# A change to a kernel

A Trainium2 kernel in Tile. Each change is traced through the code before it is run; then its result is given, and at the end why.

## The inputs

From the reference program:

~~~python
D_MODEL = 1024
BATCH = 1
SEQ = 1024
DEPTH = 1
DEC_BATCH = 8
DEC_SEQ = 4
PAST_LEN = 8192
PAGE_SIZE = 128
GM_WIDTH = D_MODEL
GM_GROUPS = 8
GM_GROUP_DIM = GM_WIDTH // GM_GROUPS
GM_CHUNK = 128
DN_HEADS = 8
DN_HEAD_DIM = D_MODEL // DN_HEADS
DN_WIDTH = DN_HEADS * DN_HEAD_DIM
DN_CONV = 4
DN_CHUNK = 64
D_FF = 2816
IN_COLS = 2 * GM_WIDTH + 4 * DN_WIDTH + 2 * DN_HEADS + 2 * D_MODEL
ALPHA = (2.0 * DEPTH) ** 0.25
BETA_INIT = (8.0 * DEPTH) ** -0.25
LN_EPS = 1e-5
RMS_EPS = 1e-6
kernel_name = 'hybrid_gmlp_gdn_macaron_deepnorm_step'
_first_inputs = setup_inputs
_narrow_inputs = setup_inputs
~~~

The reference program's inputs, by name, type and shape:

~~~text
x_prompt: float32 [1, 1024, 1024]
x_sample: float32 [8, 4, 1024]
state_conv: float32 [1, 8, 3, 3072]
state_ssm: float32 [1, 8, 8, 128, 128]
ffn1_w_up: float32 [1, 1024, 5632]
ffn1_w_down: float32 [1, 2816, 1024]
ln1_g: float32 [1, 1024]
ln1_b: float32 [1, 1024]
w_in: float32 [1, 1024, 8208]
b_in: float32 [1, 8208]
gm_v_g: float32 [1, 1024]
gm_v_b: float32 [1, 1024]
gm_w_s: float32 [1, 8, 128, 128]
gm_b_s: float32 [1, 8, 128]
dn_conv_w: float32 [1, 4, 3072]
dn_a_log: float32 [1, 8]
dn_dt_bias: float32 [1, 8]
dn_norm_w: float32 [1, 128]
w_branch_a: float32 [1, 1024, 1024]
w_branch_b: float32 [1, 1024, 1024]
w_out: float32 [1, 1024, 1024]
ln2_g: float32 [1, 1024]
ln2_b: float32 [1, 1024]
ffn2_w_up: float32 [1, 1024, 5632]
ffn2_w_down: float32 [1, 2816, 1024]
ln3_g: float32 [1, 1024]
ln3_b: float32 [1, 1024]
~~~

## The kernel

This version passes the check below. Parts that the changes do not touch are left out, as marked.

~~~python
import math
from collections import deque
from contextlib import ExitStack
import numpy as np
import concourse.bacc as bacc
import concourse.bass as bass
import concourse.tile as tile
from concourse import mybir
from concourse.bass_utils import run_bass_kernel_spmd
F32 = mybir.dt.float32
F32R = mybir.dt.float32r
I32 = mybir.dt.int32
AF = mybir.ActivationFunctionType
ALU = mybir.AluOpType
AX = mybir.AxisListType
PSUM = bass.MemoryType.PSUM
DRAM = bass.MemoryType.DRAM
P = 128
NT = 1056
NP = 1024
C = 352
NC = 3
KT = 8
NFF = 22
# ... lines 25 to 33 stand in the diff
PLN = 0
PB = 48
PCW = PB + 64
# ... lines 37 to 51 left out
    same = s // 4 == t // 4
# ... lines 53 to 63 left out
def pack(inp):
# ... lines 65 to 91 left out
    sc = a["state_conv"][0]
    sc = np.concatenate([sc[:, :, 1024:2048], sc[:, :, :1024], sc[:, :, 2048:]], 2)
# ... lines 94 to 100 left out
def unpack(r):
# ... lines 102 to 106 left out
    sp = np.asarray(r["sp"]).transpose(1, 0, 2).reshape(1, 1, 8, P, P)
# ... lines 108 to 114 left out
        self.end = 0.0
# ... lines 116 to 137 left out
class Act:
# ... lines 139 to 148 left out
    def hi(self, k, c, n=1):
        return self.tile("h", c)[:, k * C:(k + n) * C]
    def lo(self, k, c, n=1):
        return self.tile("l", c)[:, k * C:(k + n) * C]
class Stream:
# ... lines 154 to 164 left out
    def split_to(self, n):
        k, nc = self.k, self.k.nc
        while self.ns < min(n, len(self.specs)):
            i = self.ns
            self.load_to(i + 1)
            k.cur = k.pet
            _, w, sc = self.specs[i]
            raw = self.raw.pop(i)
            hi = k.row(f"wh{i}", F32R, w)
            lo = k.row(f"wl{i}", F32R, w)
            if sc == 1.0:
                nc.scalar.copy(hi, raw)
                k.tt(lo, raw, hi.bitcast(F32), ALU.subtract, 2.0)
            else:
                nc.scalar.activation(hi, raw, AF.Copy, scale=sc)
                nc.vector.scalar_tensor_tensor(out=lo, in0=raw, scalar=sc, in1=hi.bitcast(F32), op0=ALU.mult, op1=ALU.subtract)
            self.parts[i] = (hi, lo)
            self.ns += 1
    def get(self, i):
        self.split_to(i + 1)
        return self.parts[i]
class Kern:
    def __init__(self, nc, tc, I, O, scratch=None):
        self.cur = 0.0
        self.nc, self.tc, self.I, self.O = Core(self, nc), tc, I, O
        self.dbg = scratch or {}
        self.pend = []
        self.lanes = {}
# ... lines 193 to 198 stand in the diff
        return self.rows.tile([P, w], dt, name=f"{name}_{self.n}", tag="row")
    def small(self, name, w=C, dt=F32):
        self.n += 1
        return self.smalls.tile([P, w], dt, name=f"{name}_{self.n}", tag="sm")
    def tiny(self, name, w):
        self.n += 1
        return self.tinies.tile([P, w], F32, name=f"{name}_{self.n}", tag="ty")
    def big(self, name, w=4 * NT):
        self.n += 1
        return self.bigs.tile([P, w], F32, name=f"{name}_{self.n}", tag="big")
    def ps(self, name="ps"):
        self.n += 1
        return self.psum.tile([P, 512], F32, name=f"{name}_{self.n}", tag="ps")
# ... lines 212 to 214 left out
        return self.dram.tile(list(shape), F32, name="scr_" + name)
    def const(self, name, shape, dt=F32):
        return self.consts.tile(list(shape), dt, name=name)
    def tt(self, out, in0, in1, op, slack=0.4):
        v, g = self.nc.vector, self.nc.gpsimd
        n = 1
        for d in out.shape[1:]:
            n *= d
        tv, tg = max(v.end, self.cur) + 0.1 + n * 1.04e-3, max(g.end, self.cur) + 0.12 + n * 2.2e-3
        (g if tg < tv + slack else v).tensor_tensor(out=out, in0=in0, in1=in1, op=op)
    def flush(self):
        p, self.pend = self.pend, []
        for f in p:
            self.cur = self.pet
            f()
    def add_bg(self, g, lane=None, delay=0.0):
        if lane is None:
            self.n += 1
            lane = f"lane{self.n}"
        self.lanes.setdefault(lane, deque()).append([g, self.pet + delay])
        return g
    def later(self, delay, f):
        def g():
            f()
            return
            yield
        self.add_bg(g(), None, delay)
    def step(self, lane):
        q = self.lanes[lane]
        e = q[0]
        if e[1] > self.pet:
            return
        self.cur = self.pet
        try:
            d = next(e[0])
            e[1] = max(self.cur, self.pet) + (0.3 if d is None else d)
        except StopIteration:
            q.popleft()
            if q:
                q[0][1] = max(q[0][1], self.pet)
            else:
                del self.lanes[lane]
    def tick(self):
        for lane in list(self.lanes):
# ... lines 259 to 269 stand in the diff
            self.tick()
    def piece(self, mm, evac):
        mm()
        self.flush()
        if evac is not None:
            self.pend.append(evac)
    def pe(self, n, t):
        self.pet += n * t
        self.cur = max(self.cur, self.pet)
    def mm3(self, ps, ui_lhs, rhs, ks, m=P):
# ... lines 280 to 291 left out
    def unit_piece(self, ui, X, c, evac, m=P):
        hi, lo = self.st.get(ui)
        w = hi.shape[1] // KT
        ps = self.ps()
# ... lines 296 to 320 left out
    def ln_gen(self, c, which, emit):
# ... lines 322 to 327 left out
        sq = []
# ... lines 329 to 355 left out
        for i, (o, n) in enumerate(((0, 128), (128, 128), (256, 96))):
# ... lines 357 to 359 left out
        for h in range(2):
            a = self.acc4(h, c)
            v.tensor_tensor(out=a, in0=a, in1=rs[:, :C].unsqueeze(1).to_broadcast([P, 4, C]), op=ALU.mult)
            for s in range(2):
                for f in range(4 * h, 4 * h + 4):
# ... lines 365 to 370 stand in the diff
    DOWNS = [(2 * g, 2 * g + 1) for g in range(9)] + [(18,), (19, 20, 21)]
    def ffn_specs(self, i):
        out = []
        def up(j):
            for kind, o in (("a", 0), ("g", NFF)):
                out.append((self.I[f"wu{i}"][o + j].rearrange("p k c -> p (k c)"), 1024, 1.0, (kind, j)))
        for g, js in enumerate(self.DOWNS):
            for j in js:
# ... lines 379 to 383 left out
    def ffn(self, base, X, wait, last):
        nc = self.nc
        specs = self.specs
        at = {}
# ... lines 388 to 393 left out
        def up(j, c):
            if j not in H:
                H[j] = (self.row(f"hh{j}", F32R), self.row(f"hl{j}", F32R))
            hold = {}
            def ev_a(ps):
                hold["a"] = ps
            def ev_g(pg):
                pa = hold["a"]
# ... lines 402 to 423 left out
        for g, js in enumerate(self.DOWNS):
# ... lines 425 to 457 left out
        for c in range(NC):
            for f in range(KT):
# ... lines 460 to 462 left out
            self.pend.append(lambda c=c: last(c))
        return at["d", 21] + 1
    def mix_specs(self):
        I = self.I
# ... lines 467 to 474 stand in the diff
                out.append((I[kind][j].rearrange("p k c -> p (k c)"), 1024, 1.0, (n, j)))
        for c in range(NC):
            for j in range(8):
                out.append((I["wo"][j].rearrange("p k c -> p (k c)"), 1024, 0.5, ("o", c * 8 + j)))
        return out
    def block(self, keys, X, evac, major=False, wait=None, done=None, start=None):
        st, at = self.st, self.at
        if major:
            st.split_to(at[keys[0]] + 2)
            for c in range(NC):
                if wait:
                    wait(c)
                for i, key in enumerate(keys):
                    if c == 0:
                        st.split_to(at[key] + 2)
                        st.load_to(at[key] + 4)
                        if start:
                            start(key)
                    self.unit_piece(at[key], X, c, lambda ps, key=key, c=c: evac(key, c, ps), 16 if key[0] == "bd" else P)
                if done:
                    self.pend.append(lambda c=c: done(c))
        else:
            for key in keys:
                st.split_to(at[key] + 1)
                st.load_to(at[key] + 3)
                if start:
                    start(key)
                for c in range(NC):
                    self.unit_piece(at[key], X, c, lambda ps, key=key, c=c: evac(key, c, ps))
                    if c == 0:
                        st.split_to(at[key] + 2)
                        st.load_to(at[key] + 4)
    def bias(self, u):
        return self.prm[:, PB + u:PB + u + 1]
    def bd_gen(self, bdf):
        nc, con = self.nc, self.const
# ... lines 511 to 521 left out
        def t3(name):
# ... lines 523 to 526 left out
        xx = t3("xx")
# ... lines 528 to 531 left out
        nc.scalar.activation(ex, ab, AF.Exp, scale=-1.0)
# ... lines 533 to 581 left out
        pt = self.ps("gt")
# ... lines 583 to 585 left out
        gr = self.small("gr", 160)
        v.tensor_copy(gr[0:64, 0:P], pt[0:64, 0:P])
# ... lines 588 to 594 stand in the diff
        pc = self.row(f"pc{un}", F32, NP)
        self.n += 1
        sx = self.tinies.tile([P, 56], F32, name=f"sx{un}_{self.n}", tag="sx", bufs=6).rearrange("p (b x) -> p b x", x=7)
# ... lines 598 to 601 left out
    def conv_evac(self, pc, un, c, ps):
        a, b = self.nc.scalar.activation, self.bias(un)
# ... lines 604 to 625 left out
        nc.scalar.activation(th, acc, AF.Tanh, scale=0.5)
        yield
        nc.vector.scalar_tensor_tensor(out=acc, in0=th, scalar=1.0, in1=acc, op0=ALU.add, op1=ALU.mult)
    def tr8(self, src):
        nc = self.nc
        pa, pb = self.ps("ta"), self.ps("tb")
# ... lines 632 to 635 left out
    def mm8(self, lhs, rhs):
        nc = self.nc
        pa, pb = self.ps("ma"), self.ps("mb")
        for n in range(8):
            nc.tensor.matmul((pa, pb)[n // 4][:, (n % 4) * P:(n % 4 + 1) * P], lhs[:, n * P:(n + 1) * P], rhs[:, n * P:(n + 1) * P],
                             start=True, stop=True)
        self.pe(8, 0.218)
        return pa, pb
    def halves(self, x):
        return x[:, 0:512], x[:, 512:1024]
    def v3(self, x):
        return x.rearrange("p (n j) -> p n j", j=P)
    def bc(self, col, n0=0, n=8):
        return col[:, n0:n0 + n].unsqueeze(2).to_broadcast([P, n, P])
# ... lines 650 to 653 left out
    def k_gen(self, h, pc):
# ... lines 655 to 659 left out
        A = [hb[:, i * 1024:(i + 1) * 1024] for i in range(4)]
# ... lines 661 to 671 left out
        pa, pb = self.tr8(acc)
# ... lines 673 to 676 left out
        kt = A[1]
# ... lines 678 to 681 left out
        pa, pb = self.mm8(acc, acc)
        sp, rk = self.tiny("sp", 8), self.tiny("rk", 8)
# ... lines 684 to 692 left out
        kp = A[3]
# ... lines 694 to 698 left out
    def q_gen(self, h, pc):
# ... lines 700 to 703 left out
        k, gb, e2 = self.row("kr", F32, 1024), self.row("gb", F32, 1024), self.row("e2", F32, 1024)
# ... lines 705 to 708 left out
        pa, pb = self.tr8(acc)
# ... lines 710 to 715 left out
        pa, pb = self.mm8(k, acc)
# ... lines 717 to 737 left out
    def v_gen(self, h, pc):
        nc = self.nc
        acc = self.row(f"v{h}")
        yield from self.conv(pc, 16 + h, acc)
        yield
        pa, pb = self.tr8(acc)
        nc.sync.dma_start(self.scks[:, h, 64:96], acc[:, 1024:1056])
        yield
        vt = self.row("vt", F32, 1024)
        for i, x in enumerate((pa, pb)):
# ... lines 748 to 753 stand in the diff
        while self.kdone < 8:
            yield 1.0
        yield 4.0
        Ab, Tb = self.big("sA", 4096), self.big("sT", 4096)
        for h in range(8):
            for s in range(2):
                p0 = h * 16 + s * 8
                nc.sync.dma_start(Ab[p0:p0 + 8, :].rearrange("n (i j) -> n i j", j=64),
                                  self.scN[h, s * 64:(s + 1) * 64, :, s * 64:(s + 1) * 64].rearrange("i n j -> n i j"))
        nc.gpsimd.memset(Tb, 0.0)
        nc.gpsimd.memset(Tb[:, 0:4096:65], 1.0)
        A, T = Ab.rearrange("p (i j) -> p i j", j=64), Tb.rearrange("p (c j) -> p c j", j=64)
        yield 8.0
        cost = 0.0
        m0, m1 = self.row("sP", F32, 1024), self.row("sQ", F32, 1024)
        def prod(e, i, c0, o, m):
            n, w = min(16, i - c0), i - c0
            x = m[:, o:o + n * w].rearrange("p (c j) -> p c j", j=w)
            e.tensor_tensor(out=x, in0=T[:, c0:c0 + n, c0:i], in1=A[:, i, c0:i].unsqueeze(1).to_broadcast([P, n, w]), op=ALU.mult)
            return c0, n, x
        def fold(i, c0, n, x):
# ... lines 775 to 782 stand in the diff
                fold(i, *b1)
            if v.end > self.pet + 1.5:
                yield -1.0
        for s in range(4):
            nc.scalar.copy(A[:, s * 16:(s + 1) * 16, :], T[:, :, s * 16:(s + 1) * 16].rearrange("p c j -> p j c"))
# ... lines 788 to 791 left out
    def comb_gen(self, h):
        nc = self.nc
        while not self.solved:
            yield 1.0
        tt = self.row(f"tt{h}", F32, 1024)
        t3 = self.v3(tt)
        b4 = self.scT.rearrange("(h s n) (j i) -> h s j n i", s=2, n=8, i=64)
        bn = self.scTn.rearrange("(h s n) (j i) -> h s j n i", s=2, n=8, i=64)
        for s in range(2):
            nc.sync.dma_start(t3[s * 64:(s + 1) * 64, :, s * 64:(s + 1) * 64], b4[h, s])
# ... lines 802 to 816 stand in the diff
        for n in range(8):
            nc.tensor.matmul(px[0:64, n * 64:(n + 1) * 64], tn[0:64, n * 64:(n + 1) * 64], xx[0:64, n * 64:(n + 1) * 64],
                             start=True, stop=True)
        self.pe(8, 0.15)
        yield
        nc.scalar.copy(t3[0:64, :, 64:128], px[0:64].rearrange("p (n j) -> p n j", j=64))
        yield
        nc.vector.tensor_tensor(out=t3, in0=t3, in1=self.bc(self.brk[:, h, :]), op=ALU.mult)
        yield
        nc.sync.dma_start(self.sctt[:, :, h, :].rearrange("n p j -> p n j"), t3)
        self.combed += 1
    def scan_load(self, c):
# ... lines 829 to 878 stand in the diff
        nc.sync.dma_start(self.v3(z), self.scz[:, :, c * P:(c + 1) * P].rearrange("h p t -> p h t"))
        po = self.ps("oa"), self.ps("ob")
        for h in range(8):
            o = po[h // 4][:, (h % 4) * P:(h % 4 + 1) * P]
            sl = slice(h * P, (h + 1) * P)
# ... lines 884 to 891 stand in the diff
        pt = self.ps("pt"), self.ps("pt")
        for h in range(8):
            nc.tensor.transpose(pt[h // 4][:, (h % 4) * P:(h % 4 + 1) * P], on[:, h * P:(h + 1) * P], self.ident)
        self.pe(8, 0.107)
        yield
        for i, x in enumerate(pt):
            zz = self.halves(z)[i]
# ... lines 899 to 915 stand in the diff
            v.tensor_tensor(out=self.v3(on)[0:m, 4 * i:4 * i + 4], in0=self.v3(po[i])[0:m], in1=self.bc(y, 4 * i, 4)[0:m], op=ALU.mult)
    def sample_gen(self, i):
        nc = self.nc
# ... lines 919 to 924 stand in the diff
            nc.sync.dma_start(r.rearrange("p (b x) -> p b x", b=2), self.I["s0"][b:b + 2, :, hs, :].rearrange("b p h j -> p b (h j)"))
            S0 += [r[:, 0:512], r[:, 512:1024]]
# ... lines 927 to 932 stand in the diff
        sq = self.row("ssq", F32, 512)
        for g, (dst, off) in enumerate(((kt, 0), (None, 32), (vt, 64))):
# ... lines 935 to 939 left out
            if g < 2:
                nc.scalar.activation(sq[0:32], pt[0:32], AF.Square)
# ... lines 942 to 947 left out
        v.tensor_scalar(out=x[0:32], in0=self.ssk[0:32, hs, 8], scalar1=4e-6, scalar2=None, op0=ALU.add)
        v.reciprocal(t[0:32], x[0:32])
        br = self.brk[0:32, hs, 8]
        v.tensor_tensor(out=br, in0=self.beta[0:32, 8, hs], in1=t[0:32], op=ALU.mult)
# ... lines 952 to 954 left out
        self.tt(self.v3(vt)[0:32], self.v3(vt)[0:32], x[0:32].unsqueeze(2).to_broadcast(b4), ALU.mult)
        eqs = self.tiny("seq", 4)
# ... lines 957 to 965 stand in the diff
            return self.cst[0:32, o:o + 32].unsqueeze(1).to_broadcast(m4)
        v.tensor_tensor(out=d3[1], in0=d3[0], in1=mask(CM1S), op=ALU.add)
        v.tensor_tensor(out=d3[2], in0=d3[0], in1=mask(CM2S), op=ALU.add)
        nc.scalar.activation(d3[1], d3[1], AF.Exp)
        nc.scalar.activation(d3[2], d3[2], AF.Exp, scale=-1.0)
# ... lines 971 to 982 left out
        N, qk = d3[1], d3[2]
# ... lines 984 to 1039 left out
        W = kS[0:32, 0:512]
        nc.scalar.copy(W, pw[0:32])
        yield
        po = self.ps("so")
        for h in range(4):
            mm(po[0:32, h * P:(h + 1) * P], qk[:, h, :], W[:, h * P:(h + 1) * P], start=True, stop=False)
            mm(po[0:32, h * P:(h + 1) * P], ident[0:32, 0:32], qS[:, h * P:(h + 1) * P], start=False, stop=True)
        self.pe(8, 0.218)
# ... lines 1048 to 1053 stand in the diff
        pt = self.ps("spt")
        for h in range(4):
            tr(pt[:, h * 32:(h + 1) * 32], on[0:32, h * P:(h + 1) * P], ident[0:32, 0:32])
# ... lines 1057 to 1060 left out
        nc.sync.dma_start(self.scyb[hs, :, 1024:1056].rearrange("h p t -> p h t"), zs.rearrange("p (h t) -> p h t", t=32))
        eT = self.eTots.rearrange("p (b h) -> p b h", b=8)
        for h in range(4):
# ... lines 1064 to 1068 left out
            for b in range(8):
                mm(pu[b // 4][:, (b % 4) * P:(b % 4 + 1) * P], km[0:32, b * P:(b + 1) * P], W[:, h * P:(h + 1) * P],
# ... lines 1071 to 1073 left out
            for b in range(8):
                s = S0[b][:, h * P:(h + 1) * P]
                v.scalar_tensor_tensor(out=s, in0=s, scalar=eT[:, b, 4 * i + h:4 * i + h + 1], in1=pu[b // 4][:, (b % 4) * P:(b % 4 + 1) * P],
                                       op0=ALU.mult, op1=ALU.add)
# ... lines 1078 to 1093 stand in the diff
        yield
        for n in range(8):
            nc.scalar.copy(vtm[n][:, j * P:(j + 1) * P], (pa, pb)[n // 4][:, (n % 4) * P:(n % 4 + 1) * P])
        nc.scalar.copy(vtm[8][0:32, j * P:(j + 1) * P], ps[0:32, 0:P])
    def gvln_gen(self, vtm, hold):
        nc = self.nc
        v = nc.vector
# ... lines 1101 to 1106 stand in the diff
        m3 = mv.rearrange("p (n x) -> p n x", x=2)
        v.memset(mv, 1.0)
        for n in range(9):
            m = P if n < 8 else 32
            st = self.tiny("bst", 12)
            for i in range(2):
                v.bn_stats(out=st[0:m, i * 6:(i + 1) * 6], in_=vtm[n][0:m, i * 512:(i + 1) * 512])
            v.bn_aggr(out=m3[0:m, n, :], in_=st[0:m].rearrange("p (a b) -> p a b", a=2))
            yield -0.5
        vx, vy, vt = self.tiny("vx", 9), self.tiny("vy", 9), self.tiny("vt", 9)
# ... lines 1117 to 1141 left out
    def mix_gen(self, g, vtm, hold, out):
        nc = self.nc
        pa, pb, pc = self.ps("xa"), self.ps("xb"), self.ps("xc")
        sl = slice(g * P, (g + 1) * P)
        for n in range(8):
            nc.tensor.matmul((pa, pb)[n // 4][:, (n % 4) * P:(n % 4 + 1) * P], vtm[n][:, sl], hold["ws"][:, sl], start=True, stop=True)
        nc.tensor.matmul(pc[:, 0:32], vtm[8][0:32, sl], hold["wss"][0:32, g, :], start=True, stop=True)
        self.pe(9, 0.218)
        yield
        bs = hold["bs"][:, sl]
        for i, x in enumerate((pa, pb)):
            nc.vector.tensor_tensor(out=self.v3(out[:, i * 512:(i + 1) * 512]), in0=self.v3(x),
# ... lines 1154 to 1159 stand in the diff
        v = nc.vector
        self.at = {s[3]: i for i, s in enumerate(self.specs) if i >= base}
        d3 = lambda n, a, b, p=P: con(n, [p, a, b])
        self.beta = d3("beta", 9, 8)
# ... lines 1164 to 1170 stand in the diff
        nc.sync.dma_start(bbd, I["bbd"])
        hbias = con("hb", [P, 24])
        v.tensor_scalar(out=hbias, in0=self.prm[:, PB + UGA:PB + UGA + 24], scalar1=0.5, scalar2=None, op0=ALU.mult)
        nwh = self.nwh = con("nwh", [P, 1])
# ... lines 1175 to 1177 left out
        sc = self.scr
        self.scG, self.scGs = sc("G", (64, P)), sc("Gs", (8, 32))
        for n in ("kp", "kt", "qp", "qk", "vt", "tt"):
            setattr(self, "sc" + n, sc(n, (8, P, 8, P)))
        self.scN = sc("N", (8, P, 8, P))
# ... lines 1183 to 1185 left out
        self.scz, self.scyb = sc("z", (8, P, NT)), sc("yb", (8, P, NT))
        scg = {n: sc(n, (8, P, NT)) for n in ("ga", "gb")}
        scya = sc("ya", (NC, P, KT, C))
        bdf = self.row("bdf")
        pcs = {}
        gts, hold, gens, mx, vtm = {}, {}, {}, {}, {}
        def start(key):
            kind, h = key
            if kind in "kqv":
                pcs[key] = self.conv_start({"k": 0, "q": 8, "v": 16}[kind] + h)
        def evac(key, c, ps):
            kind, h = key
# ... lines 1198 to 1202 left out
            un = {"k": 0, "q": 8, "v": 16}[kind] + h
            self.conv_evac(pcs[key], un, c, ps)
            if c == 2:
                pc = pcs.pop(key)
                f = {"k": self.k_gen, "q": self.q_gen, "v": self.v_gen}[kind]
                gens[key] = self.add_bg(f(h, pc), f"{kind}{h % 2}", 0.8)
        kqv = [(n, h) for n in "kqv" for h in range(8)]
        self.block([("bd", 0)] + kqv[:3], X, evac, major=True, wait=wait, start=start)
# ... lines 1211 to 1313 stand in the diff
            gens["b", c] = self.add_bg(load_split(YB, lambda c, k, n: self.scyb[k:k + n, :, c * C:(c + 1) * C].rearrange("k p n -> p k n"), c))
        def wait_of(k):
            def w(c):
                self.flush()
                if (k, c) not in gens:
                    return
                self.drain(gens[k, c])
# ... lines 1321 to 1331 stand in the diff
            for f in range(8):
                self.split_x(MM, f, c, mv(f, c))
                if f % 4 == 3:
                    yield
            for i in range(2):
                nc.sync.dma_start(M[i].rearrange("p (k n) -> p k n", k=4)[:, :, c * C:(c + 1) * C], x1s[c, :, 4 * i:4 * i + 4, :])
            yield 5.0
            for f in range(8):
                nc.scalar.activation(mv(f, c), mv(f, c), AF.Copy, scale=ALPHA)
        def done_b(c):
            gens["m", c] = self.add_bg(m_gen(c), None, 1.0)
        self.block(pb[:3], YB, evac_p, major=True, wait=wait_of("b"), start=start_p)
# ... lines 1344 to 1347 left out
        for c in range(NC):
            self.flush()
            self.drain(gens["m", c])
# ... lines 1351 to 1359 left out
            self.pend.append(lambda c=c: last(c))
        return self.at["o", 23] + 1
    def build(self, ctx, upto="all"):
        nc, tc, I, O = self.nc, self.tc, self.I, self.O
        e = ctx.enter_context
        e(tc.manual_schedule())
        self.consts = e(tc.tile_pool(name="consts", bufs=1))
        self.rows = e(tc.tile_pool(name="rows", bufs=NROWS))
# ... lines 1368 to 1374 stand in the diff
        n1 = len(self.specs)
        self.specs += self.mix_specs()
        n2 = len(self.specs)
# ... lines 1378 to 1380 left out
        elif upto == "mix":
# ... lines 1382 to 1386 left out
        X = Act(self, "x")
# ... lines 1388 to 1397 left out
        def wait_x(c):
            for g in range(4):
                lo, hi = (t.rearrange("p (k n) -> p k n", k=2) for t in (X.lo(2 * g, c, 2), X.hi(2 * g, c, 2)))
# ... lines 1401 to 1404 left out
        gens = {}
        def waiter(w):
            def f(c):
                self.flush()
                self.drain(gens[w, c])
# ... lines 1410 to 1435 left out
        n = self.ffn(0, X, wait_x, laster(0, emit1))
        X.drop()
        self.flush()
        if upto == "ffn1":
            self.drain_all()
# ... lines 1441 to 1443 left out
        if upto == "mix":
            self.drain_all()
# ... lines 1446 to 1448 left out
        self.drain_all()
def make(nc, ins, outs, upto="all", scratch=None):
    I = {n: nc.dram_tensor("in_" + n, a.shape, mybir.dt.from_np(a.dtype), kind="ExternalInput").ap() for n, a in ins.items()}
    O = {n: nc.dram_tensor("out_" + n, s, F32, kind="ExternalOutput").ap() for n, s in outs.items()}
# ... lines 1453 to 1460 left out
~~~

## The check

Each version is built for the chip and then run in the instruction-level simulator with its race detector on. The run must end, and the outputs must be finite and agree with the reference within bounds. A version can fail by a data race, a semaphore race, a deadlock, NaN or inf, wrong values, a read of memory that it has not written, or a refusal by the build. The simulator fills memory that was never written with NaN and refuses most reads of bytes that still belong to an earlier tile. Tile gives a tile its slot at its first write; tiles of one tag take their slots in the order in which the code first writes them, while other ready work may be reordered; a deadlock over slots is found when the kernel is built.

## Change 1, to the kernel above

~~~diff
--- before.py
+++ after.py
@@ -25,9 +25,10 @@
 NH = 8
 NCH = 8
 ALPHA = 2.0 ** 0.25
-NROWS = 20
-NSMALL = 8
+NROWS = 21
+NSMALL = 7
 GC = math.sqrt(2.0 / math.pi)
+GA = 4
 CI, CU, CO, CM1, CM2, CU4, CO4, CM1S, CM2S, CBM = 0, 128, 256, 384, 512, 640, 672, 704, 736, 768
 CW = 776
 UK, UQ, UV, UU, UGA, UGB, UZ = 0, 8, 16, 24, 32, 40, 48
@@ -193,6 +194,7 @@
         self.pet = 0.0
         self.ssum = {}
         self.gdone, self.solved, self.combed, self.kdone, self.qdone = False, False, 0, 0, 0
+        self.sct, self.scw, self.scn, self.vdone, self.zdone, self.odone = {}, {}, {}, 0, 0, 0
         self.n = 0
     def row(self, name, dt=F32, w=NT):
         self.n += 1
@@ -259,11 +261,12 @@
             if lane in self.lanes:
                 self.step(lane)
     def drain(self, g):
-        for lane in list(self.lanes):
-            if any(g is e[0] for e in self.lanes[lane]):
-                while lane in self.lanes and any(g is e[0] for e in self.lanes[lane]):
-                    self.pet = max(self.pet, self.lanes[lane][0][1])
-                    self.step(lane)
+        while True:
+            q = [q for q in self.lanes.values() if any(g is e[0] for e in q)]
+            if not q:
+                return
+            self.pet = max(self.pet, q[0][0][1])
+            self.tick()
     def drain_all(self):
         while self.lanes:
             self.pet = max(self.pet, min(q[0][1] for q in self.lanes.values()))
@@ -365,6 +368,10 @@
                     o = PLN + which * 16 + f
                     emit(s, f, c, self.accv(f, c), self.prm[:, o:o + 1], self.prm[:, o + 8:o + 9])
                 yield -0.5
+    def split_to(self, t):
+        hi, lo, x = t
+        self.nc.scalar.copy(hi, x)
+        self.tt(lo, x, hi.bitcast(F32), ALU.subtract)
     def split_x(self, X, f, c, x32):
         self.nc.scalar.copy(X.hi(f, c), x32)
         self.tt(X.lo(f, c), x32, X.hi(f, c).bitcast(F32), ALU.subtract)
@@ -467,8 +474,10 @@
         out = [(I["wbd"].rearrange("p k c -> p (k c)"), 128, 1.0, ("bd", 0))]
         def wm(kind, u0, j):
             out.append((I["wm"][u0 + j].rearrange("p k c -> p (k c)"), 1024, 1.0, (kind, j)))
-        for kind, u0 in (("k", 0), ("q", 8), ("v", 16), ("gv", 56), ("z", 48), ("u", 24), ("ga", 32), ("gb", 40)):
-            for j in range(8):
+        for kind, u0, js in (("k", 0, range(8)), ("q", 8, range(8)), ("v", 16, range(8)), ("z", 48, range(8)),
+                             ("ga", 32, range(GA)), ("gv", 56, range(8)), ("ga", 32, range(GA, 8)), ("u", 24, range(8)),
+                             ("gb", 40, range(8))):
+            for j in js:
                 wm(kind, u0, j)
         for kind, n in (("wba", "pa"), ("wbb", "pb")):
             for j in range(8):
@@ -588,7 +597,6 @@
         v.tensor_copy(gr[0:8, P:P + 32], pt[0:8, P:P + 32])
         nc.sync.dma_start(self.scG, gr[0:64, 0:P])
         nc.sync.dma_start(self.scGs, gr[0:8, P:P + 32])
-        nc.sync.dma_start(self.Gbs, self.scGs.rearrange("h j -> (h j)").partition_broadcast(32))
         self.gdone = True
     def conv_start(self, un):
         nc = self.nc
@@ -748,6 +756,7 @@
             nc.vector.tensor_tensor(out=self.v3(self.halves(vt)[i]), in0=self.v3(x), in1=self.bc(self.rsi[:, h, :], 4 * i, 4), op=ALU.mult)
         yield
         nc.sync.dma_start(self.scvt[:, :, h, :].rearrange("n p j -> p n j"), self.v3(vt))
+        self.vdone += 1
     def solve_gen(self):
         nc = self.nc
         v = nc.vector
@@ -775,8 +784,13 @@
             v.tensor_reduce(out=T[:, c0:c0 + n, i:i + 1].rearrange("p c j -> p (c j)"), in_=x, axis=AX.X, op=ALU.add)
         for i in range(1, 64):
             b1 = prod(nc.gpsimd if i > 32 else v, i, 16, 0, m1) if i > 16 else None
-            fold(i, *prod(v, i, 0, 0, m0))
+            b0 = prod(v, i, 0, 0, m0)
+            if v.end > self.pet + 1.5:
+                yield -1.0
+            fold(i, *b0)
             late = [prod(v, i, c0, o, m0) for c0, o in ((32, 0), (48, 512)) if i > c0]
+            if late and v.end > self.pet + 1.5:
+                yield -1.0
             for b in late:
                 fold(i, *b)
             if b1:
@@ -802,15 +816,15 @@
         nc.gpsimd.memset(t3[64:128, :, 0:64], 0.0)
         tn = self.row(f"tn{h}", F32, 1024)
         nc.sync.dma_start(tn[0:64, 0:512].rearrange("p (n j) -> p n j", j=64), bn[h, 0])
-        nc.sync.dma_start(tn[64:128, 512:1024].rearrange("p (n j) -> p n j", j=64), self.scN[h, 64:128, :, 0:64])
+        nc.sync.dma_start(tn[64:128, 0:512].rearrange("p (n j) -> p n j", j=64), self.scN[h, 64:128, :, 0:64])
         yield 5.0
         px = self.ps("px")
         for n in range(8):
-            nc.tensor.matmul(px[0:64, n * 64:(n + 1) * 64], tn[64:128, 512 + n * 64:512 + (n + 1) * 64], t3[64:128, n, 64:128],
+            nc.tensor.matmul(px[0:64, n * 64:(n + 1) * 64], tn[64:128, n * 64:(n + 1) * 64], t3[64:128, n, 64:128],
                              start=True, stop=True)
         self.pe(8, 0.15)
         yield
-        xx = self.row("cx", F32, 512)
+        xx = tn[:, 512:1024]
         nc.scalar.copy(xx[0:64], px[0:64])
         yield
         px = self.ps("px")
@@ -829,50 +843,64 @@
         nc = self.nc
         b = self.big(f"sc{c}", 4096)
         t = [b[:, i * 1024:(i + 1) * 1024] for i in range(4)] + [self.row(f"sq{c}", F32, 1024), self.row(f"sk{c}", F32, 1024)]
-        for x, s in zip(t, (self.scvt, self.sctt, self.sckp, self.sckt, self.scqp, self.scqk)):
+        for x, s in zip(t[2:3] + t[:2] + t[3:], (self.sckp, self.scvt, self.sctt, self.sckt, self.scqp, self.scqk)):
             nc.sync.dma_start(x, s[c].rearrange("p h j -> p (h j)"))
-        return t
-    def scan_gen(self):
+        self.sct[c] = t
+    def mm4(self, lhs, rhs, g):
+        nc = self.nc
+        ps = self.ps("ma")
+        for i in range(4):
+            h = slice((4 * g + i) * P, (4 * g + i + 1) * P)
+            nc.tensor.matmul(ps[:, i * P:(i + 1) * P], lhs[:, h], rhs[:, h], start=True, stop=True)
+        self.pe(4, 0.218)
+        return ps
+    def scan_gen(self, g):
         nc = self.nc
         v = nc.vector
+        sl = slice(g * 512, (g + 1) * 512)
         S = None
         while self.combed < 8:
             yield 1.0
-        nxt = self.scan_load(0)
-        yield 6.0
+        if not self.sct:
+            self.scan_load(0)
+            self.scan_load(1)
+        yield 6.0 + 5.0 * g
         for c in range(8):
-            vt, tt, kp, kt, qp, qk = nxt
+            while c not in self.sct or self.odone < c - 1:
+                yield 0.5
+            vt, tt, kp, kt, qp, qk = self.sct[c]
             if c:
-                pa, pb = self.mm8(kp, S)
+                x = self.mm4(kp, S, g)
                 yield
-                for i, x in enumerate((pa, pb)):
-                    r = self.halves(vt)[i]
-                    v.scalar_tensor_tensor(out=r, in0=x, scalar=-1.0, in1=r, op0=ALU.mult, op1=ALU.add)
+                r = vt[:, sl]
+                v.scalar_tensor_tensor(out=r, in0=x, scalar=-1.0, in1=r, op0=ALU.mult, op1=ALU.add)
                 yield
-            pa, pb = self.mm8(tt, vt)
+            x = self.mm4(tt, vt, g)
             yield
-            W = self.row("W", F32, 1024)
-            for i, x in enumerate((pa, pb)):
-                nc.scalar.copy(self.halves(W)[i], x)
-            S2 = self.row("S", F32, 1024)
-            eT = self.eTot.rearrange("p (h n) -> p h n", h=8)[:, :, c]
+            if c not in self.scw:
+                self.scw[c] = self.row("W", F32, 1024), self.row("S", F32, 1024)
+            W, S2 = self.scw[c]
+            eT = self.eTot.rearrange("p (h n) -> p h n", h=8)[:, 4 * g:4 * g + 4, c]
             if c:
-                nc.gpsimd.tensor_tensor(out=self.v3(S2), in0=self.v3(S), in1=self.bc(eT), op=ALU.mult)
-            if c < 7:
-                nxt = self.scan_load(c + 1)
+                t = self.cur
+                nc.gpsimd.tensor_tensor(out=self.v3(S2[:, sl]), in0=self.v3(S[:, sl]), in1=self.bc(eT, 0, 4), op=ALU.mult)
+                self.cur = t
+            nc.scalar.copy(W[:, sl], x)
             yield
-            pa, pb = self.mm8(kt, W)
+            x = self.mm4(kt, W, g)
             yield
-            for i, x in enumerate((pa, pb)):
-                s = self.halves(S2)[i]
-                if c:
-                    v.tensor_tensor(out=s, in0=x, in1=s, op=ALU.add)
-                else:
-                    v.tensor_copy(s, x)
-            self.add_bg(self.o_gen(c, qp, qk, S, W), "o")
+            if c:
+                v.tensor_tensor(out=S2[:, sl], in0=x, in1=S2[:, sl], op=ALU.add)
+            else:
+                v.tensor_copy(S2[:, sl], x)
+            self.scn[c] = self.scn.get(c, 0) + 1
+            if self.scn[c] == 2:
+                self.add_bg(self.o_gen(c, qp, qk, S, W), "o")
+                if c < 6:
+                    self.scan_load(c + 2)
             S = S2
             yield
-        nc.sync.dma_start(self.O["sp"].rearrange("p h j -> p (h j)"), S)
+        nc.sync.dma_start(self.O["sp"].rearrange("p h j -> p (h j)")[:, sl], S[:, sl])
     def o_gen(self, c, qp, qk, S, W):
         nc = self.nc
         z = self.row("zr", F32, 1024)
@@ -884,8 +912,9 @@
             if c:
                 nc.tensor.matmul(o, qp[:, sl], S[:, sl], start=True, stop=False)
             nc.tensor.matmul(o, qk[:, sl], W[:, sl], start=(c == 0), stop=True)
-        self.pe(16, 0.218)
-        yield
+            if h % 2:
+                self.pe(4, 0.218)
+                yield
         on = self.row("on", F32, 1024)
         yield from self.o_norm(po, P, on, self.ssq[:, :, c])
         yield
@@ -899,17 +928,17 @@
             nc.vector.scalar_tensor_tensor(out=zz, in0=x, scalar=self.nwh, in1=zz, op0=ALU.mult, op1=ALU.mult)
         yield
         nc.sync.dma_start(self.scyb[:, :, c * P:(c + 1) * P].rearrange("h p t -> p h t"), self.v3(z))
+        self.odone += 1
     def o_norm(self, po, m, on, eq):
         nc = self.nc
         v = nc.vector
         nb = len(po)
-        sq = self.row("osq", F32, nb * 512)
         nh = nb * 4
         ms, x, y, t = self.tiny("ms", nh), self.tiny("ox", nh), self.tiny("oy", nh), self.tiny("ot", nh)
-        for i in range(nb):
-            nc.scalar.activation(sq[0:m, i * 512:(i + 1) * 512], po[i][0:m], AF.Square)
-        yield
-        v.tensor_reduce(out=ms[0:m], in_=self.v3(sq)[0:m], axis=AX.X, op=ALU.add)
+        for i in range(nh):
+            j = self.small("sj", P)
+            nc.scalar.activation(j[0:m], po[i // 4][0:m, (i % 4) * P:(i % 4 + 1) * P], AF.Square, accum_out=ms[0:m, i:i + 1])
+        yield
         v.scalar_tensor_tensor(out=x[0:m], in0=ms[0:m], scalar=1.0 / 128, in1=eq[0:m], op0=ALU.mult, op1=ALU.add)
         self.rsqrt(y[0:m], x[0:m], t[0:m])
         for i in range(nb):
@@ -919,6 +948,8 @@
         v = nc.vector
         mm, tr, ident = nc.tensor.matmul, nc.tensor.transpose, self.ident
         hs = slice(4 * i, 4 * i + 4)
+        while self.vdone < 8:
+            yield 1.0
         S0 = []
         for b in range(0, 8, 2):
             r = self.row(f"s0{b}", F32, 1024)
@@ -927,6 +958,8 @@
         ks = self.row("ks", F32, 384)
         nc.sync.dma_start(ks, self.scks[:, hs, :].rearrange("p h x -> p (h x)"))
         ksq = ks.rearrange("p (h x) -> p h x", x=96)
+        D = self.row("Ds", F32, 896)
+        nc.sync.dma_start(D[0:32, 768:896], self.scGs[hs, :].rearrange("h j -> (h j)").partition_broadcast(32))
         yield 4.0
         kv = self.row("kv", F32, 1024)
         kt, vt = self.halves(kv)
@@ -957,9 +990,8 @@
         v.tensor_scalar(out=eqs[0:32], in0=self.ssq[0:32, hs, 8], scalar1=4e-6, scalar2=1.28e-4, op0=ALU.add, op1=ALU.mult)
         self.tt(self.v3(kt)[0:32], self.v3(kt)[0:32], self.eGls[:, hs].unsqueeze(2).to_broadcast(b4), ALU.mult)
         yield
-        D = self.row("Ds", F32, 768)
         d3 = [D[0:32, n * 128:(n + 1) * 128].rearrange("p (h j) -> p h j", j=32) for n in range(6)]
-        gb = self.Gbs.rearrange("p (h j) -> p h j", j=32)[:, hs, :]
+        gb = D[0:32, 768:896].rearrange("p (h j) -> p h j", j=32)
         m4 = [32, 4, 32]
         v.tensor_tensor(out=d3[0], in0=self.Gs[:, hs].unsqueeze(2).to_broadcast(m4), in1=gb, op=ALU.subtract)
         def mask(o):
@@ -1048,6 +1080,8 @@
         yield
         on = self.row("ons", F32, 512)
         yield from self.o_norm((po,), 32, on, eqs)
+        while self.zdone < 3 * (4 * i + 4):
+            yield 1.0
         zs = self.small("zs", P)
         nc.sync.dma_start(zs.rearrange("p (h t) -> p h t", t=32), self.scz[hs, :, 1024:1056].rearrange("h p t -> p h t"))
         yield
@@ -1078,16 +1112,23 @@
         yield
         for b in range(8):
             nc.sync.dma_start(self.O["ss"][b, :, hs, :].rearrange("p h j -> p (h j)"), S0[b])
-    def gelu2(self, out, ps, b):
-        nc = self.nc
+    def biased(self, ps, b):
         x, s = self.small("gx"), self.small("gq")
-        nc.scalar.activation(x, ps[:, 0:C], AF.Identity, bias=b)
-        nc.scalar.activation(s, x, AF.Square, scale=math.sqrt(0.044715))
+        self.nc.scalar.activation(x, ps[:, 0:C], AF.Identity, bias=b)
+        self.nc.scalar.activation(s, x, AF.Square, scale=math.sqrt(0.044715))
+        return x, s
+    def gelu2(self, x, s, out=None):
+        nc = self.nc
         nc.vector.scalar_tensor_tensor(out=s, in0=s, scalar=1.0, in1=x, op0=ALU.add, op1=ALU.mult)
+        yield
         nc.scalar.activation(s, s, AF.Tanh, scale=GC)
-        nc.vector.scalar_tensor_tensor(out=out, in0=s, scalar=1.0, in1=x, op0=ALU.add, op1=ALU.mult)
-    def gv_gen(self, j, gt, vtm):
-        nc = self.nc
+        yield
+        nc.vector.scalar_tensor_tensor(out=s if out is None else out, in0=s, scalar=1.0, in1=x, op0=ALU.add, op1=ALU.mult)
+    def gv_gen(self, j, gts, vtm):
+        nc = self.nc
+        while gts.get(("n", j), 0) < 3:
+            yield 0.5
+        gt = gts[j]
         pa, pb = self.tr8(gt)
         ps = self.ps("tc")
         nc.tensor.transpose(ps[0:32, 0:P], gt[:, 1024:1056], self.ident)
@@ -1101,6 +1142,7 @@
         gr, br = self.row("gr", F32, 1024), self.row("br", F32, 1024)
         nc.sync.dma_start(gr, self.I["rows"][0, RGG:RGG + 1024].partition_broadcast(P))
         nc.sync.dma_start(br, self.I["rows"][0, RGB:RGB + 1024].partition_broadcast(P))
+        yield
         while "vtm" not in hold:
             yield 1.0
         mv = self.tiny("mv", 18)
@@ -1154,6 +1196,7 @@
                                     in1=bs.unsqueeze(1).to_broadcast([P, 4, P]), op=ALU.add)
         nc.vector.tensor_tensor(out=out[:, 1024:1056].rearrange("p (b t) -> p b t", t=4), in0=pc[:, 0:32].rearrange("p (b t) -> p b t", t=4),
                                 in1=bs[:, 0:4].unsqueeze(1).to_broadcast([P, 8, 4]), op=ALU.add)
+        hold["mixed"] = g + 1
     def mixer(self, base, X, wait, last, x1s):
         nc = self.nc
         I, con = self.I, self.const
@@ -1164,7 +1207,6 @@
         self.ssk, self.ssq, self.brk, self.rsi = (d3(n, 8, 9) for n in ("ssk", "ssq", "brk", "rsi"))
         self.Gt, self.eGl, self.eTot, self.eTots = (con(n, [P, 64]) for n in ("Gt", "eGl", "eTot", "eTots"))
         self.Gs, self.eGls, self.eGs = (con(n, [32, 8]) for n in ("Gs", "eGls", "eGs"))
-        self.Gbs = con("Gbs", [32, 256])
         self.rdt = con("rdt", [P, 16])
         bbd = con("bbd", [16, 1])
         nc.sync.dma_start(self.rdt, I["rows"][0, RAL:RAL + 16].partition_broadcast(P))
@@ -1211,103 +1253,116 @@
         gens["rsi"] = self.add_bg(self.rsi_gen())
         gens["solve"] = self.add_bg(self.solve_gen(), "delta")
         self.block(kqv[3:], X, evac, start=start)
+        def z_gen(j, c, z, t):
+            v.scalar_tensor_tensor(out=z, in0=t, scalar=1.0, in1=z, op0=ALU.add, op1=ALU.mult)
+            yield
+            nc.sync.dma_start(self.scz[j, :, c * C:(c + 1) * C], z)
+            self.zdone += 1
+        def evac_z(key, c, ps):
+            j = key[1]
+            z, t = self.small("z"), self.small("tz")
+            nc.scalar.activation(z, ps[:, 0:C], AF.Identity, bias=self.bias(UZ + j))
+            nc.scalar.activation(t, ps[:, 0:C], AF.Tanh, scale=0.5, bias=hbias[:, 16 + j:17 + j])
+            self.add_bg(z_gen(j, c, z, t), None, 0.8)
+        def evac_g(key, c, ps):
+            kind, j = key
+            t = self.small("tg")
+            i = (0 if kind == "ga" else 8) + j
+            nc.scalar.activation(t, ps[:, 0:C], AF.Tanh, scale=0.5, bias=hbias[:, i:i + 1])
+            self.later(0.8, lambda: nc.sync.dma_start(scg[kind][j, :, c * C:(c + 1) * C], t))
+        sg = [self.add_bg(self.sample_gen(i), "samp") for i in range(2)]
+        self.block([("z", j) for j in range(8)], X, evac_z)
+        self.block([("ga", j) for j in range(GA)], X, evac_g)
+        self.flush()
+        self.drain(sg[1])
+        cb = [self.add_bg(self.comb_gen(h), "comb") for h in range(8)]
+        def gt_gen(j, c, x, t):
+            yield from self.gelu2(x, t, gts[j][:, c * C:(c + 1) * C])
+            gts["n", j] = gts.get(("n", j), 0) + 1
         def evac_gv(key, c, ps):
             kind, j = key
             if c == 0:
                 gts[j] = self.row(f"gt{j}")
-            self.gelu2(gts[j][:, c * C:(c + 1) * C], ps, self.bias(56 + j))
+            self.add_bg(gt_gen(j, c, *self.biased(ps, self.bias(56 + j))), None, 1.0)
             if c == 2:
                 if not vtm:
-                    for h in range(8):
-                        self.drain(gens["v", h])
                     vtm.update({n: self.row(f"vtm{n}", F32, 1024) for n in range(9)})
-                gens["gv", j] = self.add_bg(self.gv_gen(j, gts.pop(j), vtm), "gv", 3.0)
+                gens["gv", j] = self.add_bg(self.gv_gen(j, gts, vtm), "gv", 1.0)
         self.block([("gv", j) for j in range(8)], X, evac_gv)
         gens["ln"] = self.add_bg(self.gvln_gen(vtm, hold))
+        def gv_done():
+            hold["vtm"] = 1
+            return
+            yield
+        self.flush()
+        self.add_bg(gv_done(), "gv")
+        self.block([("ga", j) for j in range(GA, 8)], X, evac_g)
+        self.flush()
+        self.drain(gens["solve"])
+        self.drain(gens["ln"])
+        self.drain(cb[7])
+        def u_gen(j, c, x, u):
+            yield from self.gelu2(x, u)
+            while hold["mixed"] <= j:
+                yield 0.5
+            v.scalar_tensor_tensor(out=u, in0=mx[j][:, c * C:(c + 1) * C], scalar=0.5, in1=u, op0=ALU.mult, op1=ALU.mult)
+            yield
+            nc.sync.dma_start(scya[c, :, j, :], u)
         def evac_u(key, c, ps):
-            j = key[1]
-            u = self.small("u2")
-            self.gelu2(u, ps, self.bias(UU + j))
-            if c == 0:
-                if j == 0:
-                    hold["u0"] = 1
-                self.drain(gens["x", j])
-            m = mx[j][:, c * C:(c + 1) * C]
-            y = self.small("ya")
-            v.scalar_tensor_tensor(out=y, in0=m, scalar=0.5, in1=u, op0=ALU.mult, op1=ALU.mult)
-            self.later(0.8, lambda: nc.sync.dma_start(scya[c, :, j, :], y))
+            self.add_bg(u_gen(key[1], c, *self.biased(ps, self.bias(UU + key[1]))), None, 1.0)
+        hold["mixed"] = 0
         def mix(j):
             if j < 8:
                 mx[j] = self.row(f"mx{j}")
                 gens["x", j] = self.add_bg(self.mix_gen(j, vtm, hold, mx[j]), "mix")
         def start_u(key):
             mix(key[1] + 1)
-        def evac_z(key, c, ps):
-            j = key[1]
-            z, t = self.small("z"), self.small("tz")
-            nc.scalar.activation(z, ps[:, 0:C], AF.Identity, bias=self.bias(UZ + j))
-            nc.scalar.activation(t, ps[:, 0:C], AF.Tanh, scale=0.5, bias=hbias[:, 16 + j:17 + j])
-            v.scalar_tensor_tensor(out=z, in0=t, scalar=1.0, in1=z, op0=ALU.add, op1=ALU.mult)
-            self.later(1.5, lambda: nc.sync.dma_start(self.scz[j, :, c * C:(c + 1) * C], z))
-        def gv_done():
-            hold["vtm"] = 1
-            return
-            yield
-        self.flush()
-        self.add_bg(gv_done(), "gv")
-        self.block([("z", j) for j in range(8)], X, evac_z)
-        self.flush()
-        self.drain(gens["solve"])
-        self.drain(gens["ln"])
         mix(0)
         self.block([("u", j) for j in range(8)], X, evac_u, start=start_u)
         self.flush()
-        vtm.clear(), mx.clear(), hold.clear()
-        for h in range(8):
-            self.add_bg(self.comb_gen(h), f"comb{h % 3}")
-        self.add_bg(self.scan_gen(), "delta")
-        def evac_g(key, c, ps):
-            kind, j = key
-            t = self.small("tg")
-            i = (0 if kind == "ga" else 8) + j
-            nc.scalar.activation(t, ps[:, 0:C], AF.Tanh, scale=0.5, bias=hbias[:, i:i + 1])
-            self.later(0.8, lambda: nc.sync.dma_start(scg[kind][j, :, c * C:(c + 1) * C], t))
+        self.drain_all()
+        for g in range(2):
+            self.add_bg(self.scan_gen(g), f"scan{g}")
         def load_split(Y, src, c):
-            t = [(k, min(3, KT - k), self.row("yr")) for k in range(0, KT, 3)]
-            for k, n, x in t:
-                nc.sync.dma_start(x[:, 0:n * C].rearrange("p (k n) -> p k n", k=n), src(c, k, n))
-            yield 5.0
-            for k, n, x in t:
-                hi, lo, x = Y.hi(k, c, n), Y.lo(k, c, n), x[:, 0:n * C]
-                nc.scalar.copy(hi, x)
-                self.tt(lo, x, hi.bitcast(F32), ALU.subtract)
-                yield -0.5
+            t = []
+            for k in range(0, KT, 3):
+                n = min(3, KT - k)
+                x = self.row("yr")[:, 0:n * C]
+                nc.sync.dma_start(x.rearrange("p (k n) -> p k n", k=n), src(c, k, n))
+                t.append((Y.hi(k, c, n), Y.lo(k, c, n), x))
+                if k:
+                    yield 4.0 if k == 3 else -0.5
+                    self.split_to(t.pop(0))
+            yield 3.0
+            for x in t:
+                self.split_to(x)
         YB, YA = Act(self, "yb"), Act(self, "ya")
         def done_g(c):
             gens["a", c] = self.add_bg(load_split(YA, lambda c, k, n: scya[c, :, k:k + n, :], c))
-        gk = [(n, j) for n in ("ga", "gb") for j in range(8)]
-        self.block(gk[:13], X, evac_g)
-        self.flush()
-        self.drain_all()
-        self.block(gk[13:], X, evac_g, major=True, done=done_g)
+        self.block([("gb", j) for j in range(5)], X, evac_g)
+        self.block([("gb", j) for j in range(5, 8)], X, evac_g, major=True, done=done_g)
         X.drop()
-        M = [self.big("m0"), self.big("m1")]
+        M = []
         tg = {}
+        scpa = sc("pa", (8, P, NT))
         def mv(f, c):
             return M[f // 4][:, (f % 4) * NT + c * C:(f % 4) * NT + (c + 1) * C]
         def start_p(key):
             kind, j = key
-            tg[key] = self.row(f"tg{kind}{j}")
-            nc.sync.dma_start(tg[key], scg["g" + kind[1]][j])
+            tg[key] = [self.row(f"tg{kind}{j}")]
+            nc.sync.dma_start(tg[key][0], scg["g" + kind[1]][j])
+            if kind == "pb":
+                tg[key].append(self.row(f"pa{j}"))
+                nc.sync.dma_start(tg[key][1], scpa[j])
         def evac_p(key, c, ps):
             kind, j = key
-            t = tg[key][:, c * C:(c + 1) * C]
-            if kind == "pa":
-                v.scalar_tensor_tensor(out=mv(j, c), in0=t, scalar=1.0, in1=ps[:, 0:C], op0=ALU.add, op1=ALU.mult)
-            else:
-                u = self.small("pm")
-                v.scalar_tensor_tensor(out=u, in0=t, scalar=1.0, in1=ps[:, 0:C], op0=ALU.add, op1=ALU.mult)
-                self.tt(mv(j, c), mv(j, c), u, ALU.add, 1.0)
+            t = tg[key][0][:, c * C:(c + 1) * C]
+            v.scalar_tensor_tensor(out=t, in0=t, scalar=1.0, in1=ps[:, 0:C], op0=ALU.add, op1=ALU.mult)
+            if kind == "pb":
+                self.tt(mv(j, c), t, tg[key][1][:, c * C:(c + 1) * C], ALU.add, 1.0)
+            elif c == 2:
+                x = tg[key][0]
+                self.later(1.0, lambda: nc.sync.dma_start(scpa[j], x))
             if c == 2:
                 tg.pop(key)
         def done_a(c):
@@ -1321,11 +1376,11 @@
             return w
         pb, pa = [("pb", j) for j in range(8)], [("pa", j) for j in range(8)]
         self.block(pa[:3], YA, evac_p, major=True, wait=wait_of("a"), start=start_p)
-        sg = [self.add_bg(self.sample_gen(i), "samp") for i in range(2)]
         self.block(pa[3:5], YA, evac_p, start=start_p)
         self.flush()
-        self.drain(sg[1])
+        self.drain_all()
         self.block(pa[5:], YA, evac_p, major=True, done=done_a, start=start_p)
+        M += [self.big("m0"), self.big("m1")]
         YA.drop()
         MM = Act(self, "mm")
         def m_gen(c):
@@ -1368,7 +1423,7 @@
         self.bigs = e(tc.tile_pool(name="bigs", bufs=2))
         self.acts = e(tc.tile_pool(name="acts", bufs=6))
         self.smalls = e(tc.tile_pool(name="smalls", bufs=NSMALL))
-        self.tinies = e(tc.tile_pool(name="tinies", bufs=16))
+        self.tinies = e(tc.tile_pool(name="tinies", bufs=11))
         self.psum = e(tc.tile_pool(name="psum", bufs=8, space=PSUM))
         self.dram = e(tc.tile_pool(name="dram", bufs=1, space=DRAM))
         self.specs = self.ffn_specs(1)
~~~

### Trace

1. Diff hunks in order.
- Constants: the row tag goes from 20 to 21 slots and smalls from 8 to 7; `GA = 4`.
- New: `sct`, `scw`, `scn`, `vdone`, `zdone`, `odone`.
- `drain` now ticks every lane.
- New `Kern.split_to`. `mix_specs` reorders the weight units.
- `bd_gen` no longer fills `Gbs`. `v_gen` counts `vdone`. `solve_gen` gains two yields.
- `comb_gen` packs `tn` and puts `xx` in its upper half.
- The scan becomes two generators of 4 heads each. `o_gen` yields inside its matmuls.
- `o_norm` uses `accum_out` with small tiles.
- `sample_gen` gets two waits and a wider `D`.
- gelu is split into generators. `mix_gen` sets `hold["mixed"]`.
- The mixer order changes: samples and combs move earlier, `scpa` is a DRAM stage, and `M` is allocated late.
- Tinies go from 16 to 11.

2. Weight stream order. `Stream.split_to` walks specs in index order, so the blocks must consume them in spec order. Specs: k, q, v, z, ga0-3, gv, ga4-7, u, gb, pa, pb. Blocks: `kqv`, z, `range(GA)`, gv, `range(GA, 8)`, u, gb 0-4, gb 5-7, pa, pb. The two agree, so no unit's parts must be held past later ones. `Kern.split_to` and `Stream.split_to` belong to different classes.

3. `drain`. It sets `pet` to the time of the target lane's head, then ticks. The head's time is then not above `pet`, so the target steps on each pass. A generator that waits on another lane yields 0.5 or 1.0, which moves `pet` on until the other lane is due. For `drain(sg[1])`, `sg[0]` stands ahead in lane "samp" and needs `zdone` of 12, then `sg[1]` needs 24. The z block has 8*3 = 24 evacuations, ga follows, and `self.flush()` precedes the drain, so all 24 generators exist. No loop without end.

4. Could `zdone >= 12` be met while z of head 3 is not yet written? Each `z_gen` has the same 0.8 delay, lanes are visited in creation order, and the pieces are 24 matmuls apart. Head 3, c=2 is the twelfth created. The vector step and the DMA of an earlier one are traced before those of a later one, so the count means the first twelve.

5. `vdone < 8` in the samples. `scks` columns 64:96 are written in `v_gen` before `self.vdone += 1`. The k and q generators start many pieces earlier, and `v_gen` itself reads `rsi`, which rests on per-head statistics. The ends of `k_gen` and `q_gen` are left out, but the printed order puts them first.

6. `D`: `[P, 896]`; slices n=0..5 cover 0:768, and the broadcast lands in `D[0:32, 768:896]`. The source is `scGs[hs, :]`, 4*32 = 128 values, written by `bd_gen` through `nc.sync.dma_start(self.scGs, ...)`. `gb` reads just those columns. The printed `Gbs` fill and reader are both gone.

7. `comb_gen`. `tn[0:64, 0:512]` and `tn[64:128, 0:512]` are loaded. The first matmul takes lhsT `tn[64:128, n*64...]` and rhs `t3[64:128, n, 64:128]`: both start at partition 64, giving the same row group. `xx[0:64]` is `tn[0:64, 512:1024]`, written by ScalarE before the second matmul reads it with `tn[0:64, 0:512]`. `tn[64:128, 512:1024]` is unwritten and unread.

8. Scan, c=0. `scan_load` zips `t[2], t[0], t[1], t[3..5]` with kp, vt, tt, kt, qp, qk, so unpacking `vt, tt, kp, kt, qp, qk` is right. Group 0 loads chunks 0 and 1. Whichever group comes first makes `scw[0]`; each writes its own 512 columns of W and S. `scn[0]` reaches 2 at the second group, which queues `o_gen(0, ..., None, W)` and loads chunk 2.
For c=3, `S` in either group is the same tile from `scw[2]`. `eT` is `[:, 4g:4g+4, 3]`, broadcast to [P, 4, P] against `v3(S[:, sl])`, also 4 blocks. GpSimd touches only SBUF there. For c=7 there is no load (`c < 6` ends with chunk 7), and each group stores its half of `sp`.
Can `o_gen` read half a W? It is queued only after both groups traced their copies.

9. `bigs` has two slots. Chunk c+2 takes chunk c's slot; the load is traced after both groups' matmuls on `kt` of c. `qp` and `qk` live in rows, so `o_gen` does not hold the big. `M` comes after `drain_all`, so the scan bigs are finished.

10. `o_gen` PSUM. For each head the pair `start=True`, `stop=True` is back to back before the next head's start in that bank, so a cleared bit never belongs to an open group, as the Trainium skill's PSUM page requires. Yields come only after odd h, between closed groups. Peak banks: scan 2, `po` 2, then `pt` 2, unit pieces about 2, which fits 8.

11. `o_norm`: 8 activations read 128 columns of `po`, write junk `sj`, and put the sum in `ms[:, i]`. All 8 columns are written before `ms[0:m]` is read. With nb=1 it is 4 columns. Each `sj` is free once written, so the 7 smalls are not held by them.

12. Smalls in the gelu paths: x and s per piece. A generator starts 1.0 after its evacuation and takes a few short yields, below the roughly 3.6 us of a piece, so about 4 to 6 are live. `u_gen` also waits for `hold["mixed"] > j`; `mix(0)` is queued before the block and `mix(j+1)` at each key, so the wait is short. `hold["u0"]` is no longer set; since the old order drained `ln` before u, `gvln_gen` cannot depend on it, and the printed `mix_gen` does not.

13. Rows, the main pressure. In gv: vtm 9, weights 6 (two hi/lo pairs and two raws), gt 2, comb or solve 2, giving 19 of 21. Samples: four S0, ks, Ds, kv and a few work rows, with weights 6 and solve 2, about 20.
Scan beside gb: sq/sk of up to three chunks 6, W and S 5, zr and on 2, weights 6, giving 19. In the gb 5-7 major block the weights grow to 10, while by then 15 pieces have passed and the scan is near its end (about 11 rows or fewer), plus yr 2. This touches 21 or slightly more.
An excess only delays a first write unless the release sits behind it on the same queue. The zr release is a sync DMA and raw loads may share that queue (lines left out), so a cycle cannot be excluded.

14. Tinies at 11: `o_norm` 4 plus `eqs` is 5; `gvln_gen` about 5. The overlap of k and q generators lies in left-out lines.

15. DRAM stages. `scpa[j]` is stored by `later(1.0, ...)` at c=2; for j 0-4 `drain_all` closes it, and for 5-7 the pb block with `start_p` of those keys comes many pieces later. `x` is a local, so the closure is sound after `tg.pop`. `scyb` is read by `gens["b", c]` only after `drain_all`. `load_split`: k=0,3,6 appended, two popped, the last split at the end.

16. Space: rows +4224 B, smalls -1408, `Gbs` -1024, five tinies fewer: growth under 2 KiB. The printed pools sum to about 200 KB without consts, and the rest cannot be formed.

17. Weighing. No dataflow, index or ordering fault follows from the printed lines. The riskiest new access is `o_gen` reading W and S filled by two generators, closed by `if self.scn[c] == 2:`. What remains is a slot cycle over rows in the gb major block, possible but not shown. The forecast is a pass, with a deadlock as the main alternative.

Verdict before the run: it passes the check (chance of passing: 69 in 100).

### Result

The version deadlocked.

~~~text
DeadlockException: Deadlock detected!
Tile tgpa2_2388_16724 (needed by I-16725, InstDMACopy from kernel.py::1353) is waiting for a slot of tag 'row' of pool 'rows' (bufs=21); all of that tag's slots are held by S_2304_16338, S_2363_16610, W_2362_16609, sk6_2275_16147, sk7_2325_16396, sq6_2274_16146, sq7_2324_16395, tgpa0_2354_16573, tgpa1_2383_16674, w135_2382_16672, w136_2387_16722, wh131_2276_16180, wh132_2348_16565, wh133_2380_16668, wh134_2385_16718, wl131_2277_16181, wl132_2349_16566, wl133_2381_16669, wl134_2386_16719, yr_2379_16658, zr_2345_16542.
If the tiles on a line above must be live at the same time, raise bufs= for their tag or give some of them another tag.
  line 1513, in kernel: make(nc, ins, OUTS)
  line 1508, in make: with tile.TileContext(nc) as tc, ExitStack() as ctx:
~~~

## Trying a fix

The first write of `tgpa2`, a load in `start_p`, finds all 21 row slots held by tiles with uses still to come in the code. The count is 8 scan rows (`S_2304`, `S_2363`, `W_2362`, `sq6`, `sk6`, `sq7`, `sk7`, `zr_2345`), 8 halves `wh131` to `wl134`, raws `w135` and `w136`, `tgpa0`, `tgpa1` and one `yr`. The block `pa[:3]` is major, so three gates and ten weight rows stay live together. Step 13 feared the gb block, but here the scan outlives gb. The change put `drain_all` only after `pa[3:5]`. A repair must finish scan and `o_gen` rows before the major pa block. More slots would cost 4224 bytes each, so draining just before `pa[:3]` is preferred; the flush queues the last YA load first.

~~~diff
--- before.py
+++ after.py
@@ -1376,4 +1376,6 @@
             return w
         pb, pa = [("pb", j) for j in range(8)], [("pa", j) for j in range(8)]
+        self.flush()
+        self.drain_all()
         self.block(pa[:3], YA, evac_p, major=True, wait=wait_of("a"), start=start_p)
         self.block(pa[3:5], YA, evac_p, start=start_p)
~~~

While draining, rows are at most about 12 for the scan, 4 for weights and 2 to 4 for `yr`, so 18 to 20 of 21. The pa block then needs 10 weight rows and 3 gates. In pb, 10 weight rows, 6 gate and `pa` rows and about 3 others make 19. Waits on finished `a` generators return at once. No space is added. The main risk is a fault in later code that this deadlock hid; a pass is likelier. Chance of passing: 77 in 100.

The patched version passed the check.

The run confirms that finishing the scan before `pa[:3]` cures the deadlock; the patched version was not run on a chip. It gives up the overlap of the scan, and of the `YA` loaders still running, with pa 0 to 4, and keeps the scan's overlap with gb. "only after `pa[3:5]`" overlooks the `drain_all()` after the u block, which precedes the scan. "must finish scan and `o_gen` rows" is too strong: needing fewer rows could serve too, for example with a block that is not major, which was not run.

## Why change 1 failed

First writes of a tag go in code order, as the text of the check says. So a later row such as `on` waits behind the waiting load, while `zr` is released only after `on` has been written and the `scyb` store has read `zr`. That store is also on `nc.sync`, behind the load. Either edge can close a cycle; which of them the build met is not shown, since the message names no pair.

Before the change `drain_all()` stood between `gk[:13]` and the last gate units, so the scan had ended before any pa unit took a row.

On a chip. The build stops while the instructions are being ordered, so no program exists and nothing reaches a chip.

The trace in hindsight. Step 13 went wrong. It counted rows beside the scan only for gb and took "the scan is near its end (about 11 rows or fewer)" from a piece count, without stepping the scan.

No step visited `self.block(pa[:3], YA, evac_p, major=True, wait=wait_of("a"), start=start_p)` for rows. The printed order has nothing between gb and this block but `X.drop()` and setup, and `wait_of("a")` waits only for the loader: its drain ticks every lane but stops when the loader ends. The patched version puts the missing `drain_all()` there.

Step 13 rightly left the queue of the raw loads open, since those lines are not printed, but it did not look at `start_p`, whose loads, like the `scyb` store, print `nc.sync`. Its sentence that an excess only delays a first write unless the release sits behind it on the same queue is too narrow: the order of first writes within the tag can close a cycle too.

Step 1 noted that the mixer order changed, but no step asked what the old `drain_all()` protected. The suspicion of a row cycle was right; it was placed in gb and left as merely possible.

Step 2 rightly found that the two orders agree, but its conclusion that no unit's parts must be held past later ones is false for a major block. `pa[:3]` needs the parts of pa 0 again in its second and third passes, after those of pa 1 to 3 have been split; that is why `wh131` and `wl131` are still among the holders.

To carry over. When a change moves a `drain_all()` later, count the tag's live tiles in every block that now overlaps the undrained generators, including the tiles a major block holds until its last pass. Then ask whether a holder's release stands after the waiting write on the same queue, or needs, directly or through other work, the waiting tile itself or a later first write of the same tag.
